# A change to a kernel

A Trainium2 kernel in raw Bass. Each change is traced through the code before it is run; then its result is given, and at the end why.

## The inputs

From the reference program:

~~~python
D_MODEL = 1024
BATCH = 1
SEQ = 512
DEPTH = 2
DEC_BATCH = 8
DEC_SEQ = 8
PAST_LEN = 2048
PAGE_SIZE = 128
HEAD_DIM = 64
MIX_WIDTH = 3 * D_MODEL // 4
MEM_WIDTH = D_MODEL - MIX_WIDTH
MEM_HEADS = MEM_WIDTH // HEAD_DIM
N_MEM = 256
N_HEADS = MIX_WIDTH // HEAD_DIM
KV_HEADS = 4
GROUP = N_HEADS // KV_HEADS
KV_WIDTH = KV_HEADS * HEAD_DIM
CONV_WIDTH = 3
CMP_BLOCK = 32
CMP_STRIDE = 16
SEL_BLOCK = 64
N_SEL = 16
WINDOW = 512
ROT_DIM = HEAD_DIM // 4
ROPE_THETA = 500000.0
NORM_EPS = 1e-6
FORCE_BONUS = 1e4
Q_BLOCK = 64
N_CONV_LAYERS = (DEPTH + 1) // 2
N_NSA_LAYERS = DEPTH // 2
CONV_SPLITS = (MEM_WIDTH, MEM_WIDTH, MIX_WIDTH, MIX_WIDTH, MIX_WIDTH, MIX_WIDTH)
NSA_SPLITS = (MEM_WIDTH, MEM_WIDTH, MIX_WIDTH) + (KV_WIDTH,) * 6 + (3 * N_HEADS, MIX_WIDTH)
CONV_IN = sum(CONV_SPLITS)
NSA_IN = sum(NSA_SPLITS)
kernel_name = 'hybrid_shortconv_nsa_memory_decoder_step'
_drawn_inputs = setup_inputs
def setup_inputs(seed: int = 0) -> dict:
    key = jax.random.key(seed)
    ks = jax.random.split(key, 24)
    f32 = jnp.float32
    n_pages = PAST_LEN // PAGE_SIZE
    n_used = DEC_BATCH * n_pages
    n_pool = n_used + max(1, n_used // 4)
    w_keep = min(WINDOW, PAST_LEN)
    def nrm(k, shape, s=1.0):
        return s * jax.random.normal(k, shape, f32)
    page_table = jax.random.permutation(ks[6], n_pool)[:n_used].reshape(DEC_BATCH, n_pages).astype(jnp.int32)
    return {
        'x_prompt': nrm(ks[0], (BATCH, SEQ, D_MODEL)),
        'x_sample': nrm(ks[1], (DEC_BATCH, DEC_SEQ, D_MODEL)),
        'mem_prompt': nrm(ks[2], (BATCH, N_MEM, D_MODEL)),
        'cache_mem_kv': nrm(ks[3], (DEPTH, DEC_BATCH, N_MEM, 2, MEM_HEADS, HEAD_DIM)),
        'cache_cmp_kv': nrm(ks[4], (N_NSA_LAYERS, n_pool, PAGE_SIZE, 2, KV_HEADS, HEAD_DIM)),
        'cache_sel_kv': nrm(ks[5], (N_NSA_LAYERS, n_pool, PAGE_SIZE, 2, KV_HEADS, HEAD_DIM)),
        'page_table': page_table,
        'state_conv': nrm(ks[7], (N_CONV_LAYERS, DEC_BATCH, CONV_WIDTH - 1, MIX_WIDTH)),
        'state_win_kv': nrm(ks[8], (N_NSA_LAYERS, DEC_BATCH, w_keep, 2, KV_HEADS, HEAD_DIM)),
        'norm_g': 1.0 + nrm(ks[9], (DEPTH, D_MODEL), 0.1),
        'final_norm_g': 1.0 + nrm(ks[10], (D_MODEL,), 0.1),
        'mem_norm_g': 1.0 + nrm(ks[11], (DEPTH, D_MODEL), 0.1),
        'w_mem_kv': nrm(ks[12], (DEPTH, D_MODEL, 2 * MEM_WIDTH), D_MODEL ** -0.5),
        'w_in_conv': nrm(ks[13], (N_CONV_LAYERS, D_MODEL, CONV_IN), D_MODEL ** -0.5),
        'conv_w': nrm(ks[14], (N_CONV_LAYERS, CONV_WIDTH, MIX_WIDTH), CONV_WIDTH ** -0.5),
        'w_in_nsa': nrm(ks[15], (N_NSA_LAYERS, D_MODEL, NSA_IN), D_MODEL ** -0.5),
        'cmp_pos_w': (CMP_BLOCK ** -0.5) * (1.0 + nrm(ks[16], (N_NSA_LAYERS, 2, CMP_BLOCK, HEAD_DIM), 0.2)),
        'cmp_phi': nrm(ks[17], (N_NSA_LAYERS, 2, HEAD_DIM, HEAD_DIM), HEAD_DIM ** -0.5),
        'w_out': nrm(ks[18], (DEPTH, D_MODEL, D_MODEL), D_MODEL ** -0.5),
    }
def setup_inputs(seed=0):
    import zlib
    import numpy as np
    out = dict(_drawn_inputs(seed))
    spreads = {}
    factors = {'cache_sel_kv': 4.319}
    for name, (base, spread) in spreads.items():
        noise = np.random.default_rng([zlib.crc32(name.encode()), seed]).standard_normal(out[name].shape)
        drawn = base * np.exp(spread * noise) if base else spread * noise
        out[name] = jnp.asarray(drawn.astype(out[name].dtype))
    for name, factor in factors.items():
        out[name] = (out[name] * factor).astype(out[name].dtype)
    return out
~~~

## The kernel

This version passes the check below. Parts that the changes do not touch are left out, as marked.

~~~python
from contextlib import ExitStack
import numpy as np
import concourse.bass as bass
from concourse import mybir
F32 = mybir.dt.float32
I32 = mybir.dt.int32
ALU = mybir.AluOpType
ACT = mybir.ActivationFunctionType
AX = mybir.AxisListType.X
D = 1024
KD = D // 128
SEQ = 512
NB, NT = 8, 8
NS = NB * NT
PT = SEQ // 128
# ... lines 16 to 69 left out
for _n, _w in [("ident", 128), ("causal", 128), ("cmp_add", 128), ("cmp_mul", 128), ("same_gt", 128),
# ... lines 71 to 96 left out
    else:
        NSA_WORK += [(_n, "full", t, (t,)) for t in range(TT)]
C0_BLOCKS = 4
SILUS = 8
MEM_TURNS = [("k", 0), ("k", 1), ("p", 0), ("p", 1), ("k", 2), ("k", 3), ("p", 2), ("p", 3), ("k", 4), ("k", 5),
             ("p", 4), ("p", 5), ("s", 0), ("p", 6), ("p", 7), ("k", 6), ("k", 7), ("s", 1), ("s", 2), ("s", 3)]
def mem_taker(kind, i):
    return "A" if kind == "k" or i % 2 else "D"
# ... lines 105 to 110 stand in the diff
    def value(self, each, plus, base=0):
        rest = base + each * self.n + plus
        if isinstance(self.i, int):
            return self.i * self.per * each + rest
        assert rest > 0
        return self.i * (self.per * each) + rest
    def at(self, stride, plus=0):
        return self.i * (self.per * stride) + (self.n * stride + plus)
class Links:
# ... lines 120 to 126 left out
    def link(self, ins):
        self.did(ins)
        self.settle()
# ... lines 130 to 134 left out
def build(nc, I, O):
    ctx = ExitStack()
    with ctx:
# ... lines 138 to 141 left out
        PS = ctx.enter_context(nc.psum_tensor("PS", [128, 8, 512], F32))
        gates_dram = nc.dram_tensor("gates_scratch", [NS, 36], F32, kind="Internal").ap()
# ... lines 144 to 176 left out
        P1.append(at(20992, 1280).rearrange("p (t c) -> p t c", t=TT))
# ... lines 178 to 194 left out
        QT = at(26112, 3072).rearrange("p (r g c) -> p r g c", r=3, g=2)
# ... lines 196 to 213 left out
        SP = [at(2560 * n, 2560) for n in range(3)]
        PT_ = [at(13312 + 2560 * n, 2560) for n in range(2)]
        FUT = at(7680, 512)
        CSP = at(12288, 512)
        CPT = at(12800, 512)
# ... lines 219 to 300 left out
        pa_s, pa_m, pa_p, pa_n, pa_t, pa_ca, pa_cd, pa_v, pa_mix = [
            sem("pa_" + n) for n in ("scored", "max", "probs", "normed", "p_turned", "copied_act", "copied_dve",
                                     "values", "mixed")]
        pc_s, pc_m, pc_p, pc_n, pc_t, pc_c = [
            sem("pc_" + n) for n in ("scored", "shifted", "probs", "normed", "p_turned", "copied")]
# ... lines 306 to 341 left out
            return 2 * (x % 2) + gg
        def p_blocks(b):
            if b < 2:
                return [(b, ti, 0, 128 * ti) for ti in range(PT)]
            if b < 4:
                return [(b - 2, ti, 1, 128 * (ti - 1)) for ti in range(1, PT)] + [(b - 2, 3, 3, 384)]
            return [(gg, ti, 2, 256 * gg + 128 * (ti - 2)) for gg in range(2) for ti in (2, 3)]
        def p_column(gg, j):
# ... lines 350 to 356 stand in the diff
        def mem_turn(kind, i):
            return MEM_TURNS.index((kind, i))
        def mem_bank(kind, i):
            return 4 + mem_turn(kind, i) % 2
        def mem_took(l, n):
            who = mem_taker(*MEM_TURNS[n])
            each = [mem_taker(*w) for w in MEM_TURNS]
            return mt_a if who == "A" else mt_d, l * each.count(who) + each[:n + 1].count(who)
# ... lines 365 to 393 left out
        def _(sp):
# ... lines 395 to 502 left out
            sp.wait_ge(pa_t, BANKS_OF_P * (UNITS - 2))
            quad_load(sp, 0, 2, range(2), sa_lo)
            sp.wait_ge(pa_t, BANKS_OF_P * (UNITS - 1))
            quad_load(sp, 0, 3, range(2), sa_lo)
            sp.wait_ge(pa_s, PT * UNITS)
# ... lines 508 to 537 left out
        def _(pool):
# ... lines 539 to 607 left out
            pool.wait_ge(pa_t, BANKS_OF_P * (UNITS - 2))
            quad_load(pool, 0, 2, range(2, 4), sa_hi)
            pool.wait_ge(pa_t, BANKS_OF_P * (UNITS - 1))
# ... lines 611 to 621 left out
        def _(act):
# ... lines 623 to 650 left out
            for l in range(2):
                for m in range(2):
                    act.wait_ge(product, 2 * l + m + 1)
                    nc.scalar.copy(MKV[l][:, m, :], PS[:, 2 * l + m, :]).then_inc(kv_taken, 1)
            for l in range(2):
                act.wait_ge(kt_turned, l + 1)
                nc.scalar.copy(KTm[l].rearrange("p g m -> p (g m)"), PS[:, 4 + l, :]).then_inc(kt_taken, 1)
# ... lines 658 to 668 left out
            def copy_rows(b):
                for r in range(2):
                    act.wait_ge(cp_sum, 2 * b + r + 1)
                    nc.scalar.copy(CR[r], PS[:, 6 + r, :]).then_inc(cp_rows, 1)
# ... lines 673 to 676 left out
            def keep_blocks(b):
                act.wait_ge(cp_phi, b + 1)
                nc.scalar.copy(KC[:, :, b, 0:NC], PS[:, 7, 0:256].rearrange("p (g n) -> p g n", g=2)[:, :, 0:NC])
                nc.scalar.copy(VC[0:NC, b, :], PS[0:NC, 7, 256:512]).then_inc(cp_took, 1)
            for c in range(CT):
# ... lines 682 to 691 left out
                nc.scalar.copy(Cb[:, 384:576], PS[:, 4, 0:192]).then_inc(c_copied, 1)
# ... lines 693 to 707 left out
            def mem_act(l):
# ... lines 709 to 714 left out
                def exps(n):
                    T, pr = l * PT + n, n % 2
                    act.wait_ge(ma_m, 2 * (T + 1))
                    if n >= 2:
                        act.wait_ge(ma_t, 2 * (T - 1))
                    for h in range(4):
                        nc.scalar.activation(Pm[pr][:, h, :], PS[:, 2 * pr + h % 2, 256 * (h // 2):256 * (h // 2) + 256],
                                             ACT.Exp, bias=rs(60 + 8 * pr + h, 61 + 8 * pr + h),
                                             accum_out=rs(76 + 8 * pr + h, 77 + 8 * pr + h)).then_inc(ma_p, 1)
                def keys(b):
# ... lines 725 to 727 left out
                    nc.scalar.copy(KTb[l][b % 4].rearrange("p g m -> p (g m)"), PS[:, mem_bank("k", b), :]).then_inc(mt_a, 1)
                def probs(i):
                    n, g = i // 2, i % 2
                    act.wait_ge(ma_t, 2 * PT * l + i + 1)
                    nc.scalar.copy(PTm[l][g][:, :, 128 * n:128 * n + 128],
# ... lines 733 to 742 left out
                def sample_probs(p):
# ... lines 744 to 746 left out
                    nc.scalar.copy(SPTm[l][p % 2], PS[:, mem_bank("s", p), :]).then_inc(mt_a, 1)
                exps(0)
                keys(0)
                keys(1)
                exps(1)
# ... lines 752 to 754 left out
                exps(2)
                sample_exps(0)
                probs(3)
                exps(3)
# ... lines 759 to 781 left out
            for e, (n, kind, i, banks) in enumerate(NSA_WORK):
                c = CHUNK_ORDER[n]
                act.wait_ge(product, PBASE[B_N] + e + 1)
                if kind == "gate":
# ... lines 786 to 789 left out
                elif kind == "half":
                    if i < PT:
                        ins = nc.scalar.copy(P1[c][:, i, :], PS[:, i, 0:256])
                    else:
                        nc.scalar.copy(P1[c][0:NS, i, 0:128], PS[0:NS, i, 0:128])
                        ins = nc.scalar.copy(P1[c][0:NS, i, 128:256], PS[NS:128, i, 0:128])
                elif i < PT:
                    ins = nc.scalar.copy(P1[c][:, i, :], PS[:, i, :])
                else:
                    nc.scalar.copy(P1[c][0:NS, i, 0:256], PS[0:NS, i, 0:256])
                    ins = nc.scalar.copy(P1[c][0:NS, i, 256:512], PS[NS:128, i, 0:256])
# ... lines 801 to 815 left out
            for j in range(10):
                act.wait_ge(r_turned, j + 1)
                if j < 6:
                    nc.scalar.activation(QT[:, j // 2, j % 2, :], PS[:, j % 4, :], ACT.Copy, scale=-SCALE).then_inc(r_took, 1)
                else:
                    K = (KTs, KTw)[(j - 6) // 2]
                    nc.scalar.copy(K[:, j % 2, :], PS[:, j % 4, :]).then_inc(r_took, 1)
            act.wait_ge(cp_sum, PAGE_TILES // 2 + PT)
            nc.scalar.copy(CRp[0:NCP, :], PS[0:NCP, 2, :]).then_inc(cp_rows, 1)
            act.wait_ge(cp_turned, NB + 1)
            nc.scalar.copy(BLp[:, :, 0:NCP], PS[:, 3, :].rearrange("p (s c) -> p s c", s=4)[:, :, 0:NCP]
# ... lines 827 to 829 left out
            for gg in range(2):
                nc.scalar.copy(KCp[64 * gg:64 * gg + 64, :, 32 * gg:32 * gg + NCP],
                               PS[64 * gg:64 * gg + 64, 5, 0:256].rearrange("p (g n) -> p g n", g=2)[:, :, 0:NCP])
            for h in range(KVH):
                ins = nc.scalar.copy(VCp[32 * h:32 * h + NCP, h // 2, 64 * (h % 2):64 * (h % 2) + 64],
                                     PS[0:NCP, 5, 256 + 64 * h:320 + 64 * h])
            ins.then_inc(cp_took, 1)
            def cmp_exps(r):
                act.wait_ge(pc_m, r + 1)
                nc.scalar.activation(CSP, CSP, ACT.Exp, scale=-1.0).then_inc(pc_p, 1)
            def cmp_copy(r):
# ... lines 841 to 847 stand in the diff
                ti = KEY_TILES[0][i]
                nk, o = 128 * (ti + 1), KEY_TILES[1][ti]
                act.wait_ge(pa_m, 4 * u + i + 1)
                for gg in range(2):
                    S = SP[u % 3][:, 1280 * gg + o:1280 * gg + o + nk]
                    c = 4 * gg + ti
                    ins = nc.scalar.activation(S, S, ACT.Exp, bias=unit_stats(u, "max")[:, c:c + 1], scale=-1.0,
                                               accum_out=unit_stats(u, "sum")[:, c:c + 1])
                ins.then_inc(pa_p, 1)
            def copies(u, b):
                g = BANKS_OF_P * u + b
# ... lines 859 to 872 stand in the diff
                copies(u, 2)
                exps(u + 2, 1)
                exps(u + 2, 2)
                exps(u + 2, 3)
                if u % 4 == 1 and u // 4 < 2:
                    cmp_exps(u // 4 + 1)
                if u % 4 == 3 and u // 4 < 2:
                    cmp_copy(u // 4 + 1)
            def front(t, prev):
                def took(first, last):
                    for j in range(first, last):
                        act.wait_ge(sa_ft, t.value(10, j + 1, base=START.sa_ft))
                        if j < 8:
                            nc.scalar.copy(skv(t.at(1), j // 2)[:, 2 * (j % 2):2 * (j % 2) + 2, 0:256],
                                           PS[:, 6 + j % 2, :].rearrange("p (q c) -> p q c", q=2)).then_inc(sa_fa, 1)
                        else:
                            nc.scalar.copy(SWKT[:, j - 8, :], PS[:, 6 + j % 2, :]).then_inc(sa_fa, 1)
# ... lines 890 to 913 left out
            def back(t, fronts):
                for j in range(0, 6, 2):
                    act.wait_ge(sa_bt, t.value(6, j + 1, base=START.sa_bt))
                    act.wait_ge(sa_used, t.value(6, j - 1, base=START.sa_used))
                    nc.scalar.copy(SPT[0], PS[:, 6, :].rearrange("p (s c) -> p s c", s=4)).then_inc(sa_ba, 1)
# ... lines 919 to 925 left out
        def _(pe):
            def mm(out, lhsT, rhs, start=True, stop=True):
                return nc.tensor.matmul(out, lhsT, rhs, start=start, stop=stop, skip_group_check=True)
            def turn(out, in_):
                return nc.tensor.transpose(out, in_, ident[0:in_.shape[0], 0:in_.shape[0]])
            pe.wait_ge(const_in, 48)
            def norm_turns(first, count):
                for j in range(first, first + count):
                    pe.wait_ge(scaled, j + 1)
                    for half in range(2):
# ... lines 936 to 938 left out
                        for k in range(4):
                            ins = turn(PS[:, n % 4, 128 * k:128 * k + 128],
# ... lines 941 to 944 left out
            for l in range(2):
                pe.wait_ge(w_in[l], 16)
                for m in range(2):
                    for k in range(KD):
                        ins = mm(PS[:, 2 * l + m, :], memT[l][:, k, 128 * m:128 * m + 128], W[l][:, k, :],
                                 k == 0, k == KD - 1)
                    ins.then_inc(product, 1)
            for l in range(2):
                pe.wait_ge(kv_taken, 2 * (l + 1))
                for g in range(2):
                    for m in range(2):
                        ins = turn(PS[:, 4 + l, 256 * g + 128 * m:256 * g + 128 * m + 128],
                                   MKV[l][:, m, 128 * g:128 * g + 128])
                ins.then_inc(kt_turned, 1)
            def chunk(src, Wb, taken, beside=None):
                for t in range(TT):
                    if taken is not None:
                        pe.wait_ge(*taken(t))
                    for k in range(KD):
                        if t < PT:
                            ins = mm(PS[:, t, :], src[:, k, 128 * t:128 * t + 128], Wb[:, k, :], k == 0, k == KD - 1)
                        else:
                            for h in range(2):
                                ins = mm(PS[64 * h:64 * h + 64, t, 0:256], src[:, k, SEQ:SEQ + NS],
# ... lines 969 to 976 left out
            for i in range(C0_BLOCKS):
                for k in range(KD):
                    mm(PS[:, 2 * i, 0:384], W[0][:, k, 128 * i:128 * i + 128], HT[:, k, 0:384], k == 0, k == KD - 1)
                    ins = mm(PS[:, 2 * i + 1, 0:192], W[0][:, k, 128 * i:128 * i + 128], HT[:, k, 384:576], k == 0,
# ... lines 981 to 983 left out
            def sums(A, Bp, p, tiles, per, name, out):
                n, o = per * tiles, per * (tiles - 1 - p)
                mm(out, C(name)[:, o:o + n], A, p == 0, False)
                mm(out, C(name)[:, o + 1:o + 1 + n], Bp, False, p == tiles - 1).then_inc(cp_sum, 1)
            def turn_blocks(rows, bank, nch):
                for s in range(4):
                    ins = turn(PS[:, bank, 128 * s:128 * s + nch], rows[0:nch, 128 * s:128 * s + 128])
                ins.then_inc(cp_turned, 1)
            def phi(BL, bank, nch):
                for g in range(2):
                    mm(PS[:, bank, 128 * g:128 * g + nch], S("phi_k"), BL[:, g, 0:nch])
                for g in range(2):
                    ins = mm(PS[0:nch, bank, 256 + 128 * g:384 + 128 * g], BL[:, 2 + g, 0:nch], S("phi_v"))
                ins.then_inc(cp_phi, 1)
            def page_sums(T):
# ... lines 999 to 1006 left out
                for tp in range(2):
                    for m in range(2):
                        p = 64 * tp + 32 * m
                        ins = mm(PS[p:p + 32, 6 + r, :], C("chunk4")[:, o:o + 32], rows_of(T - 1 + tp)[m])
# ... lines 1011 to 1047 left out
            def mem_pe(l):
# ... lines 1049 to 1052 left out
                def scores(n):
                    T, pr = l * PT + n, n % 2
                    if n >= 2:
                        pe.wait_ge(ma_p, 4 * (T - 1))
                    for h in range(4):
                        o = 64 * (h % 2)
                        ins = mm(PS[:, 2 * pr + h % 2, 256 * (h // 2):256 * (h // 2) + 256],
                                 MQT[l][o:o + 64, h // 2, 128 * n:128 * n + 128], KTm[l][o:o + 64, h // 2, :])
                    ins.then_inc(ma_s, 1)
# ... lines 1062 to 1070 left out
                def values(g):
                    pe.wait_ge(*mem_took(l, mem_turn("p", 6 + g)))
                    if g == 0:
                        pe.wait_ge(ma_p, 4 * PT * (l + 1))
                    for m in range(2):
                        for hh in range(2):
                            h = 256 + 128 * g + 64 * hh
                            ins = mm(PS[64 * hh:64 * hh + 64, g, :], MKV[l][:, m, h:h + 64], PTm[l][g][:, 2 * hh + m, :],
                                     m == 0, m == 1)
                    ins.then_inc(ma_o, 1)
# ... lines 1081 to 1101 left out
                def sample_turns(p):
                    pe.wait_ge(ms_p, NB // 2 * l + p + 1)
                    bank_free("s", p)
                    for i in range(2):
                        for m in range(2):
                            c = 128 * (2 * i + m)
                            ins = turn(PS[:, mem_bank("s", p), c:c + 128], SPs[l][(2 * p + i) % 4][:, 128 * m:128 * m + 128])
                    ins.then_inc(ms_t, 1)
                def sample_values(p):
# ... lines 1111 to 1113 left out
                    for i in range(2):
                        b = 2 * p + i
                        pe.wait_ge(ms_vin[b % 4], 32 * l + 16 * (b // 4 + 1))
                        for m in range(2):
                            for h in range(4):
                                c = 128 * (2 * i + m) + 32 * h
                                ins = mm(PS[32 * h:32 * h + 32, 2, 64 * b:64 * b + 64], SPTm[l][p % 2][:, c:c + 32],
                                         MCv[b % 4][:, m, 64 * h:64 * h + 64], m == 0, m == 1)
                    ins.then_inc(ms_o, 1)
                scores(0)
                scores(1)
# ... lines 1125 to 1128 left out
                scores(2)
# ... lines 1130 to 1134 left out
                scores(3)
# ... lines 1136 to 1146 left out
                values(0)
                values(1)
# ... lines 1149 to 1157 left out
                for b in range(NB):
                    ins = turn(PS[0:HD, 4 + b // 4, 128 * (b % 4):128 * (b % 4) + 128], SOm[l][:, b, :])
# ... lines 1160 to 1180 left out
            for e, (n, kind, i, banks) in enumerate(NSA_WORK):
# ... lines 1182 to 1189 left out
                for k in range(KD):
                    first, last = k == 0, k == KD - 1
                    if kind == "gate":
                        o = 128 * i if CHUNK_ORDER[n] == 0 else 256 + 128 * (i - 2) if i < 4 else 128 * (i - 4)
                        mm(PS[:, banks[0], 0:384], W[w][:, k, o:o + 128], HT[:, k, 0:384], first, last)
                        ins = mm(PS[:, banks[1], 0:192], W[w][:, k, o:o + 128], HT[:, k, 384:576], first, last)
                    else:
                        wide = 512 if kind == "full" else 256
                        if i < PT:
                            ins = mm(PS[:, i, 0:wide], HT[:, k, 128 * i:128 * i + 128], W[w][:, k, 0:wide], first, last)
                        else:
                            for h in range(2):
                                ins = mm(PS[64 * h:64 * h + 64, i, 0:wide // 2], HT[:, k, SEQ:SEQ + NS],
# ... lines 1203 to 1206 left out
            for j in range(TT):
                for k in range(KD):
                    ins = mm(PS[:, 5, 36 * j:36 * j + 36], HT[:, k, 128 * j:128 * j + 128], Wg[:, k, :], k == 0, k == KD - 1)
# ... lines 1210 to 1216 left out
            for j in range(10):
                if j >= 4:
                    pe.wait_ge(r_took, j - 3)
                for t in range(PT):
# ... lines 1221 to 1225 left out
                    ins = turn(PS[:, j % 4, 128 * t:128 * t + 128], src)
                ins.then_inc(r_turned, 1)
            for j in range(6):
                r, g = j // 2, j % 2
                src = P1[1 + r // 2][0:NS, PT, 256 * (r % 2) + 128 * g:256 * (r % 2) + 128 * g + 128]
                ins = turn(PS[:, 6, 64 * j:64 * j + 64], src)
            ins.then_inc(r_turned, 1)
            for j in range(4):
                src = P1[3 + j // 2][0:NS, PT, 256 + 128 * (j % 2):384 + 128 * (j % 2)]
                ins = turn(PS[:, 7, 64 * j:64 * j + 64], src)
            ins.then_inc(r_turned, 1)
            pe.wait_ge(r_took, 10)
            for p in range(PT):
                pe.wait_ge(cp_ra, NB * NTL + p + 1)
                pe.wait_ge(cp_rb, NB * NTL + p + 1)
                sums(PA[p % 2], PB[p % 2], p, PT, 8, "chunk", PS[0:8 * PT, 2, :])
            pe.wait_ge(cp_rows, 2 * NB + 1)
            turn_blocks(CRp, 3, NCP)
# ... lines 1244 to 1261 stand in the diff
                    return
                r, gp, s = unit(u)
                x, ti = 4 * u + i, KEY_TILES[0][i]
                nk = 128 * (ti + 1)
                if x >= 2:
                    pe.wait_ge(pa_m, x - 1)
                for gg in range(2):
                    o = 64 * gg
                    ins = mm(PS[:, score_bank(x, gg), 0:nk], QT[o:o + 64, r, gp, 128 * ti:128 * ti + 128],
                             (KTs, KTw)[s][o:o + 64, gp, 0:nk])
                ins.then_inc(pa_s, 1)
# ... lines 1273 to 1283 stand in the diff
                if s == 0:
                    pe.wait_ge(pc_c, r + 1)
# ... lines 1286 to 1293 stand in the diff
                        ins = mm(PS[64 * gg:64 * gg + 64, 6, 128 * j:512], P1[4 + s][:, j, h:h + 64],
                                 PT_[u % 2][:, c:c + n], False, s == 1 and j == PT - 1)
                ins.then_inc(pa_v, 1)
# ... lines 1297 to 1321 stand in the diff
                pe.wait_ge(sa_ba, t.value(3, -3, base=START.sa_ba))
                pe.wait_ge(sa_bd, t.value(3, -3, base=START.sa_bd))
                for j in range(10):
                    if j >= 2:
                        pe.wait_ge(sa_fa if FRONT[j - 2] == "A" else sa_fd, front_value(t, j - 2))
                    if j < 8:
                        if j % 2 == 0:
                            places = 2 if j else 3
                            pe.wait_ge(sa_lo[j // 2][number % places], 32 * (number // places + 1))
                            pe.wait_ge(sa_hi[j // 2][number % places], 32 * (number // places + 1))
                        for q in range(2):
                            for g in range(2):
                                ins = turn(PS[:, 6 + j % 2, 256 * q + 128 * g:256 * q + 128 * g + 128],
                                           skv(number, j // 2)[:, 2 * (j % 2) + q, 128 * g:128 * g + 128])
                    else:
                        if j == 8:
                            pe.wait_ge(sa_w[number % 3], 16 * (number // 3 + 1))
                        for p in range(4):
                            ins = turn(PS[:, 6 + j % 2, 128 * p:128 * p + 128], SWI[number % 3][:, p, 128 * (j - 8):128 * (j - 7)])
                    ins.then_inc(sa_ft, 1)
                    if j == 1:
                        pe.wait_ge(sa_new, t.value(1, 0))
                        for g in range(2):
                            ins = mm(PS[:, 5, 0:NC], QZ[:, g, number, :],
                                     KC[:, g, bass.ds(t.at(1), 1), 0:NC].rearrange("p a n -> p (a n)"), g == 0, g == 1)
                        ins.then_inc(sa_cs, 1)
                    if j == 7:
                        pe.wait_ge(sa_cn, t.value(1, 1))
                        mm(PS[:, 5, 384:384 + NC], C("same_gt"), SPC[n][:, 0:NC]).then_inc(sa_imp, 1)
            def out_turn(number):
                pe.wait_ge(sa_mix, number)
                turn(PS[0:HD, 1, 0:128], SO).then_inc(sa_y, 1)
            def middle(t):
# ... lines 1355 to 1360 left out
                def four(lower, upper):
                    for gp in range(2):
                        for o, parts in ((0, lower), (1, upper)):
                            g, p = 2 * gp + o, 64 * o
                            for bank, c, w, K in parts:
                                ins = mm(PS[32 * g:32 * g + 32, bank, c:c + w],
                                         QZ[p:p + 64, gp, number, 32 * g:32 * g + 32], K(p, gp))
# ... lines 1368 to 1371 left out
                def part(c):
                    return [(c, 0, 512, lambda p, gp: skv(number, c)[p:p + 64, :, 128 * gp:128 * gp + 128])]
                def new(s):
                    return 5, 128 + 64 * s, 64, lambda p, gp: Kn[p:p + 64, s, gp, :]
                both([(4, 0, 512, lambda p, gp: SWKT[p:p + 64, gp, :])], [new(0), new(1)]).then_inc(sa_part, 1)
# ... lines 1377 to 1381 left out
            def back(t, fronts):
# ... lines 1383 to 1391 left out
                def turns(j):
                    if j < 2:
                        pe.wait_ge(sa_fa, t.value(FRONT.count("A"), FRONT.count("A") * fronts + j - 1))
                    pe.wait_ge(sa_ba if j % 2 == 0 else sa_bd, t.value(3, j // 2, base=START.sa_ba))
                    for q, (p, _, _, _, _) in enumerate(tiles[4 * j:4 * j + 4]):
                        ins = turn(PS[0:p.shape[1], 6 + j % 2, 128 * q:128 * q + 128], p)
                    ins.then_inc(sa_bt, 1)
                pe.wait_ge(sa_p, t.value(3, 2, base=START.sa_p))
                turns(0)
                pe.wait_ge(sa_p, t.value(3, 3, base=START.sa_p))
                for j in range(6):
                    if j < 5:
                        turns(j + 1)
                    pe.wait_ge(sa_ba if j % 2 == 0 else sa_bd, t.value(3, j // 2 + 1, base=START.sa_ba))
                    for q, (p, v, out, first, last) in enumerate(tiles[4 * j:4 * j + 4]):
                        for g in range(KVH):
                            ins = mm(out[32 * g:32 * g + 32], SPT[j % 2][0:p.shape[1], q, 32 * g:32 * g + 32],
# ... lines 1409 to 1419 left out
        def _(dve):
            lk = Links(dve, dve_links)
            tt, tcopy, ts = nc.vector.tensor_tensor, nc.vector.tensor_copy, nc.vector.tensor_scalar
# ... lines 1423 to 1429 left out
            def take_h(j, outs):
                for half in range(2):
                    n = 2 * j + half
                    dve.wait_ge(h_turned, n + 1)
                    for dst, g in outs:
                        ins = tt(dst[:, 4 * half:4 * half + 4, :],
# ... lines 1436 to 1440 left out
            lk.link(nc.vector.memset(at(25856, 256), 0.0))
            for r in range(2):
                for tp in range(2):
                    for m in range(2):
# ... lines 1445 to 1447 left out
                        ins = tcopy(SEL[r][p:p + 32, first + skip:first + 32], ident[p:p + 32, p + skip:p + 32])
# ... lines 1449 to 1455 left out
            def page_tile(T):
# ... lines 1457 to 1461 left out
                tt(tile_view(made[0]), tile_view(PG[T % 2]), tile_pos("tile_pos0"), ALU.mult).then_inc(cp_a, 1)
                tt(tile_view(made[1]), tile_view(PG[T % 2]), tile_pos("tile_pos1"), ALU.mult).then_inc(cp_b, 1)
                dve.wait_ge(cp_a, T + 1)
                tt(made[0][:, 0:1024], made[0][:, 0:1024], made[0][:, 1024:2048], ALU.add).then_inc(cp_half, 1)
                dve.wait_ge(cp_b, T + 1)
                tt(made[1][:, 0:1024], made[1][:, 0:1024], made[1][:, 1024:2048], ALU.add).then_inc(cp_half, 1)
# ... lines 1468 to 1470 left out
                tt(rows[0], made[0][:, 0:512], made[0][:, 512:1024], ALU.add).then_inc(cp_ra, 1)
                dve.wait_ge(cp_half, 2 * T + 2)
                tt(rows[1], made[1][:, 0:512], made[1][:, 512:1024], ALU.add).then_inc(cp_rb, 1)
# ... lines 1474 to 1480 left out
            for c in range(CT):
# ... lines 1482 to 1501 left out
                tcopy(CS[:, 18 * c:18 * c + 2], Up[:, 512:514]).then_inc(state_kept, 1)
# ... lines 1503 to 1516 left out
                tt(Y[:, 384:576], Y[:, 384:576], PS[:, 5, 0:192], ALU.mult).then_inc(b_used, 1)
# ... lines 1518 to 1525 left out
            def mem_dve(l, YT):
# ... lines 1527 to 1531 left out
                lk.link(nc.vector.memset(QZm[l], 0.0))
                tcopy(QZm[l][:, :, :, 0:NT], MQT[l][:, :, SEQ:SEQ + NS].rearrange("p g (b t) -> p g b t", b=NB)
# ... lines 1534 to 1541 left out
                def norm(n):
                    T, pr = l * PT + n, n % 2
                    w = rs(92 + 4 * pr, 96 + 4 * pr)
                    dve.wait_ge(ma_p, 4 * (T + 1))
                    lk.link(nc.vector.reciprocal(w, rs(76 + 8 * pr, 80 + 8 * pr)))
                    for h in range(4):
                        ins = ts(Pm[pr][:, h, :], Pm[pr][:, h, :], w[:, h:h + 1], None, ALU.mult)
                    ins.then_inc(ma_n, 1)
                def probs(i):
                    n, g = i // 2, i % 2
                    dve.wait_ge(ma_t, 2 * PT * l + i + 1)
                    tcopy(PTm[l][g][:, :, 128 * n:128 * n + 128],
# ... lines 1554 to 1558 left out
                def sample_probs(p):
# ... lines 1560 to 1562 left out
                    tcopy(SPTm[l][p % 2], PS[:, mem_bank("s", p), :]).then_inc(mt_d, 1)
                def gated(g):
                    dve.wait_ge(ma_o, 2 * l + g + 1)
                    tt(YT[:, g, 0:SEQ], PS[:, g, :], MGT[l][:, g, 0:SEQ], ALU.mult).then_inc(ma_done, 1)
                maxes(0)
                maxes(1)
                norm(0)
                probs(0)
                maxes(2)
                norm(1)
# ... lines 1573 to 1575 left out
                norm(2)
# ... lines 1577 to 1579 left out
                norm(3)
# ... lines 1581 to 1587 left out
                lk.link(nc.vector.reciprocal(rs(104, 112), rs(104, 112)))
                dve.wait_ge(ms_o, NB // 2 * (l + 1))
                tt(SOm[l], PS[:, 2, :].rearrange("p (b d) -> p b d", b=NB), bc(rs(104, 112), HD), ALU.mult).then_inc(ms_n, 1)
                dve.wait_ge(ms_y, l + 1)
                for h in range(4):
                    o, g = 64 * (h % 2), h // 2
                    ins = tt(YT[o:o + 64, g, SEQ:SEQ + NS].rearrange("p (b t) -> p b t", b=NB),
# ... lines 1595 to 1598 left out
            def add_out(first, l):
                for n in range(2):
                    for t in range(TT):
# ... lines 1602 to 1604 left out
                        if t < PT:
                            xs = X[:, t, 512 * n:512 * n + 512]
                            tt(xs, xs, PS[:, t, :], ALU.add).then_inc(out_added, 1)
                        else:
                            for h in range(2):
                                xs = X[0:NS, t, 512 * n + 256 * h:512 * n + 256 * h + 256]
                                ins = tt(xs, xs, PS[NS * h:NS * h + NS, t, 0:256], ALU.add)
# ... lines 1612 to 1614 left out
            def finish(t):
# ... lines 1616 to 1619 left out
                lk.link(nc.vector.reciprocal(q, q))
# ... lines 1621 to 1640 left out
            for g in range(KVH):
                o, gp = 64 * (g % 2), g // 2
                for r in range(GRP):
                    ins = ts(QZ[o:o + 64, gp, :, 32 * g + 8 * r:32 * g + 8 * r + 8],
                             PS[o:o + 64, 6, 64 * (2 * r + gp):64 * (2 * r + gp) + 64].rearrange("p (b t) -> p b t", b=NB),
# ... lines 1646 to 1648 left out
            tcopy(Kn.rearrange("p s g n -> p (s g n)"), PS[:, 7, 0:256]).then_inc(r_spread, 2)
            for p in range(PT):
                if p >= 2:
                    dve.wait_ge(cp_sum, PAGE_TILES // 2 + p - 1)
                tt(heads(PA[p % 2][:, 0:256]), heads(P1[2][:, p, 256:512]), row_pos("pos0", 0), ALU.mult)
                tt(heads(PA[p % 2][:, 256:512]), heads(P1[3][:, p, 0:256]), row_pos("pos0", 1), ALU.mult
# ... lines 1655 to 1659 left out
            lk.did(nc.vector.memset(FUT[:, 0:384], 0.0))
            lk.link(ts(FUT[:, 384:512], C("causal"), -1.0, None, ALU.mult))
            def each(ap):
                return ap.rearrange("p (t g n) -> p t g n", t=PT, g=KVH)
            def seen(name):
                return C(name).rearrange("p (t n) -> p t n", t=PT).unsqueeze(2).to_broadcast([128, PT, KVH, 32])
            def cmp_shift(r):
                low = rs(300, 316).rearrange("p (t g) -> p t g", t=PT)
# ... lines 1668 to 1674 stand in the diff
                total, w = [rs(o, o + 16).rearrange("p (t g) -> p t g", t=PT) for o in (316, 332)]
                dve.wait_ge(pc_p, r + 1)
                lk.link(tt(each(CSP), each(CSP), seen("cmp_mul"), ALU.mult))
                lk.link(nc.vector.tensor_reduce(total, each(CSP), AX, ALU.add))
                lk.link(ts(w, total, 1e-30, None, ALU.max))
                lk.link(nc.vector.reciprocal(w, w))
                lk.link(tt(w, w, Gate[:, 0:PT, 4 * r:4 * r + 4], ALU.mult))
                tt(each(CSP), each(CSP), bc(w, 32), ALU.mult).then_inc(pc_n, 1)
            def lows(u, i):
                if u >= UNITS:
                    return
                x, ti = 4 * u + i, KEY_TILES[0][i]
                nk, o = 128 * (ti + 1), KEY_TILES[1][ti]
                dve.wait_ge(pa_s, x + 1)
                if u >= 3:
                    dve.wait_ge(pa_t, BANKS_OF_P * (u - 2))
                    dve.wait_ge(pa_n, 2 * (u - 2))
                for gg in range(2):
                    c = 4 * gg + ti
                    ins = causal_add(SP[u % 3][:, 1280 * gg + o:1280 * gg + o + nk], PS[:, score_bank(x, gg), 0:nk],
                                     FUT[:, 512 - nk:512], 1.0, 3e38, ALU.add, ALU.min, unit_stats(u, "max")[:, c:c + 1])
                ins.then_inc(pa_m, 1)
            def norm(u):
                if u >= UNITS:
                    return
                r, gp, s = unit(u)
                w = unit_stats(u, "weight")
                w3 = w.rearrange("p (g t) -> p g t", g=2)
                c = 12 * (s + 1) + 4 * r + 2 * gp
                dve.wait_ge(pa_p, 4 * (u + 1))
                lk.link(ts(w, unit_stats(u, "sum"), 1e-30, None, ALU.max))
                lk.link(nc.vector.reciprocal(w, w))
                lk.link(tt(w3, w3, Gate[:, 0:PT, c:c + 2].rearrange("p t g -> p g t"), ALU.mult))
                for gg in range(2):
                    for ti in range(PT):
                        o = 1280 * gg + KEY_TILES[1][ti]
                        S = SP[u % 3][:, o:o + 128 * (ti + 1)]
                        ins = ts(S, S, w[:, 4 * gg + ti:4 * gg + ti + 1], None, ALU.mult)
                    ins.then_inc(pa_n, 1)
            def copies(u, b):
                g = BANKS_OF_P * u + b
# ... lines 1716 to 1733 stand in the diff
                if u >= 2 and u % 2 == 0:
                    mix(u // 2 - 1)
                copies(u, 3)
                lows(u + 2, 2)
                lows(u + 2, 3)
                copies(u, 4)
                if u % 4 == 1 and u // 4 < 2:
                    cmp_shift(u // 4 + 1)
                if u % 4 == 2 and u // 4 < 2:
                    cmp_norm(u // 4 + 1)
            mix(5)
            def front(t, prev):
                n = t.n % 2
                def took(j):
                    dve.wait_ge(sa_ft, t.value(10, j + 1, base=START.sa_ft))
                    tcopy(skv(t.at(1), j // 2)[:, 2 * (j % 2):2 * (j % 2) + 2, 0:256], PS[:, 6 + j % 2, :].rearrange("p (q c) -> p q c", q=2)
                          ).then_inc(sa_fd, 1)
                def cmp_max():
                    dve.wait_ge(sa_cs, t.value(1, 1))
# ... lines 1753 to 1759 left out
                lk.link(ts(rs(155, 156), rs(141, 142), 1e-30, None, ALU.max))
                lk.link(nc.vector.reciprocal(rs(155, 156), rs(155, 156)))
# ... lines 1762 to 1765 left out
                lk.link(tcopy(SIMP[:, 1:1 + NC], PS[:, 5, 384:384 + NC]))
                lk.link(tt(SCH, SIMP[:, 1:129], SIMP[:, 0:128], ALU.add))
                lk.link(nc.vector.tensor_reduce(SSC[:, 0:NSB - 1], SCH.rearrange("p (n c) -> p n c", c=4), AX, ALU.add))
                lk.link(tt(SS2[:, 0:NSB], SSC[:, 0:NSB], C("forced")[:, 0:NSB], ALU.add))
                for k in range(2):
                    step_dve()
                    lk.link(nc.vector.max(SM8, SS2[:, 0:NSB]))
                    step_dve()
                    lk.link(nc.vector.match_replace(SS2[:, 0:NSB], SM8, SS2[:, 0:NSB], -1.0))
                ts(SMB[:, 0:NSB], SS2[:, 0:NSB], 0.0, NEG, ALU.is_ge, ALU.mult).then_inc(sa_mask, 1)
            def masks(t, cmp_max):
# ... lines 1777 to 1781 left out
                lk.did(tcopy(SNM, cst[:, bass.ds(t.at(-NT, CONST["new_add"][0] + NT * (NB - 1)), 64)]))
                lk.link(tt(PS[:, 4, 0:8], PS[:, 4, 0:8], C("win_add"), ALU.add))
# ... lines 1784 to 1786 left out
                lk.link(nc.vector.tensor_reduce(rs(147, 148), PS[:, 4, :], AX, ALU.max))
# ... lines 1788 to 1806 left out
            def back(t, fronts):
                def took(j):
# ... lines 1809 to 1811 left out
                    tcopy(SPT[1][:, 0:k, :], PS[:, 7, 0:128 * k].rearrange("p (s c) -> p s c", s=k)).then_inc(sa_bd, 1)
                took(1)
                dve.wait_ge(sa_p, t.value(3, 3, base=START.sa_p))
                lk.link(tt(rs(153, 154), rs(153, 154), rs(154, 155), ALU.add))
                lk.link(ts(rs(156, 158), rs(152, 154), 1e-30, None, ALU.max))
                lk.link(nc.vector.reciprocal(rs(156, 158), rs(156, 158)))
                gr = Grow[:, bass.ds(t.at(1), 1), :].squeeze(1)
                lk.did(tcopy(rs(170, 173), gr))
                lk.link(tt(rs(158, 160), rs(156, 158), gr[:, 1:3], ALU.mult))
# ... lines 1821 to 1823 left out
                lk.link(ts(SO, PS[:, 1, 0:HD], rs(170, 171), None, ALU.mult))
                took(5)
                dve.wait_ge(sa_used, t.value(6, 6, base=START.sa_used))
                lk.link(stt(SO, PS[:, 1, HD:2 * HD], rs(159, 160), SO, ALU.mult, ALU.add))
                stt(SO, PS[:, 0, 0:HD], rs(158, 159), SO, ALU.mult, ALU.add).then_inc(sa_mix, 1)
                dve.wait_ge(sa_y, t.value(1, 1, base=START.sa_y))
                for g in range(KVH):
                    o, gp = 64 * (g % 2), g // 2
                    ins = tcopy(HT[o:o + 64, 2 + gp:7 + gp:2, bass.ds(t.at(NT, SEQ), NT)],
# ... lines 1833 to 1840 left out
            lk.link(nc.vector.memset(SSC, 0.0))
            sample_phase(front, middle, back)
            dve.wait_ge(sa_done, START.sa_done + NB)
            tt(HT[:, 2:8, SEQ:SEQ + NS], HT[:, 2:8, SEQ:SEQ + NS], ZT[:, :, SEQ:SEQ + NS], ALU.mult).then_inc(sz_done, 1)
# ... lines 1845 to 1852 left out
def pair_value(t, each):
    return t.i * each + (t.n // 2 + 1) * each
def constants():
# ... lines 1856 to 1863 left out
    seen = (16 * np.arange(32)[None, None, :] + 31 <= q_pos).reshape(128, 128)
    put("cmp_add", np.where(seen, 0.0, NEG))
    put("cmp_mul", seen)
# ... lines 1867 to 1947 left out
~~~

## The check

Each version is built for the chip and then run in the instruction-level simulator with its race detector on. The run must end, and the outputs must be finite and agree with the reference within bounds. A version can fail by a data race, a semaphore race, a deadlock, NaN or inf, wrong values, a read of memory that it has not written, or a refusal by the build. The simulator fills memory that was never written with NaN and refuses most reads of bytes that still belong to an earlier tile.

## Change 1, to the kernel above

~~~diff
--- before.py
+++ after.py
@@ -105,6 +105,16 @@
 KEY_TILES = [(3, 2, 1, 0), (0, 128, 384, 768)]
 UNITS = 2 * GRP * 2
 BANKS_OF_P = 5
+ACT_COPIES = 3
+P_USERS = [("cmp_scores", 0)]
+for _u in range(UNITS):
+    P_USERS += [("turns", BANKS_OF_P * _u + _b) for _b in range(BANKS_OF_P)]
+    if _u in (0, 3, 7):
+        P_USERS.append(("cmp_turns", (_u + 1) // 4))
+    if _u in (1, 4):
+        P_USERS.append(("cmp_scores", 1 + _u // 4))
+def p_bank(*user):
+    return (4, 5, 7)[P_USERS.index(user) % 3]
 class Turn:
     def __init__(self, i, n, per):
         self.i, self.n, self.per = i, n, per
@@ -350,7 +360,14 @@
             return (512 * gg, 1024 + 512 * gg, 2048 + 256 * gg, 1408 + 512 * gg)[j]
         def copied(g):
             u, b = g // BANKS_OF_P, g % BANKS_OF_P
-            return (pa_ca, 3 * u + b + 1) if b < 3 else (pa_cd, 2 * u + b - 2)
+            rest = BANKS_OF_P - ACT_COPIES
+            return (pa_ca, ACT_COPIES * u + b + 1) if b < ACT_COPIES else (pa_cd, rest * u + b - ACT_COPIES + 1)
+        def p_released(*user):
+            i = P_USERS.index(user)
+            if i < 3:
+                return None
+            kind, n = P_USERS[i - 3]
+            return {"turns": lambda: copied(n), "cmp_scores": lambda: (pc_m, n + 1), "cmp_turns": lambda: (pc_c, n + 1)}[kind]()
         def unit_stats(u, what):
             o = 200 + 32 * (u % 3) + {"max": 0, "sum": 8, "weight": 16}[what]
             return rs(o, o + 8)
@@ -841,7 +858,7 @@
                 act.wait_ge(pc_t, r + 1)
                 if r:
                     act.wait_ge(pa_v, 4 * r - 1)
-                nc.scalar.copy(CPT, PS[:, 7, :]).then_inc(pc_c, 1)
+                nc.scalar.copy(CPT, PS[:, p_bank("cmp_turns", r), :]).then_inc(pc_c, 1)
             def exps(u, i):
                 if u >= UNITS:
                     return
@@ -859,14 +876,21 @@
                 act.wait_ge(pa_t, g + 1)
                 if u >= 2:
                     act.wait_ge(pa_v, u - 1)
-                nc.scalar.copy(PT_[u % 2][:, 512 * b:512 * b + 512], PS[:, 4 + g % 2, :]).then_inc(pa_ca, 1)
+                nc.scalar.copy(PT_[u % 2][:, 512 * b:512 * b + 512], PS[:, p_bank("turns", g), :]).then_inc(pa_ca, 1)
             for i in range(PT):
                 exps(0, i)
             cmp_exps(0)
+            copies(0, 0)
+            copies(0, 1)
             for i in range(PT):
                 exps(1, i)
+            for b in range(2, ACT_COPIES):
+                copies(0, b)
+            exps(2, 0)
             cmp_copy(0)
-            for u in range(UNITS):
+            for i in range(1, PT):
+                exps(2, i)
+            for u in range(1, UNITS):
                 copies(u, 0)
                 copies(u, 1)
                 exps(u + 2, 0)
@@ -1244,18 +1268,22 @@
             pe.wait_ge(cp_cols, NB + 1)
             phi(BLp, 5, NCP)
             pe.wait_ge(cp_took, NB + 1)
+            def p_turn(*user):
+                if p_released(*user):
+                    pe.wait_ge(*p_released(*user))
+                return p_bank(*user)
             def cmp_scores(r):
-                if r:
-                    pe.wait_ge(pc_c, r)
+                bank = p_turn("cmp_scores", r)
                 for ti in range(PT):
                     for gp in range(2):
-                        ins = mm(PS[:, 7, 128 * ti + 64 * gp:128 * ti + 64 * gp + 64], QT[:, r, gp, 128 * ti:128 * ti + 128],
+                        ins = mm(PS[:, bank, 128 * ti + 64 * gp:128 * ti + 64 * gp + 64], QT[:, r, gp, 128 * ti:128 * ti + 128],
                                  KCp[:, gp, :])
                 ins.then_inc(pc_s, 1)
             def cmp_turns(r):
                 pe.wait_ge(pc_n, r + 1)
+                bank = p_turn("cmp_turns", r)
                 for ti in range(PT):
-                    ins = turn(PS[:, 7, 128 * ti:128 * ti + 128], CSP[:, 128 * ti:128 * ti + 128])
+                    ins = turn(PS[:, bank, 128 * ti:128 * ti + 128], CSP[:, 128 * ti:128 * ti + 128])
                 ins.then_inc(pc_t, 1)
             def scores(u, i):
                 if u >= UNITS:
@@ -1273,11 +1301,10 @@
             def turns(u, b):
                 g = BANKS_OF_P * u + b
                 pe.wait_ge(pa_n, 2 * u + (1 if b in (0, 2) else 2))
-                if g >= 2:
-                    pe.wait_ge(*copied(g - 2))
+                bank = p_turn("turns", g)
                 for gg, ti, j, c in p_blocks(b):
                     o = 1280 * gg + KEY_TILES[1][ti] + 128 * j
-                    ins = turn(PS[:, 4 + g % 2, c:c + 128], SP[u % 3][:, o:o + 128])
+                    ins = turn(PS[:, bank, c:c + 128], SP[u % 3][:, o:o + 128])
                 ins.then_inc(pa_t, 1)
             def values(u):
                 r, gp, s = unit(u)
@@ -1286,8 +1313,8 @@
                     if u:
                         pe.wait_ge(pa_mix, u // 2)
                     mm(PS[:, 6, :], VCp[:, gp, :], CPT, True, False)
-                pe.wait_ge(pa_ca, 3 * (u + 1))
-                pe.wait_ge(pa_cd, 2 * (u + 1))
+                pe.wait_ge(pa_ca, ACT_COPIES * (u + 1))
+                pe.wait_ge(pa_cd, (BANKS_OF_P - ACT_COPIES) * (u + 1))
                 for j in range(PT):
                     for gg in range(2):
                         h, c, n = 128 * gp + 64 * gg, p_column(gg, j), 512 - 128 * j
@@ -1297,25 +1324,35 @@
             for i in range(PT):
                 scores(0, i)
             cmp_scores(0)
-            for i in range(PT):
-                scores(1, i)
+            scores(1, 0)
+            scores(1, 1)
+            turns(0, 0)
+            turns(0, 1)
+            scores(1, 2)
+            scores(1, 3)
+            turns(0, 2)
+            turns(0, 3)
+            scores(2, 0)
+            scores(2, 1)
+            turns(0, 4)
             cmp_turns(0)
-            for u in range(UNITS):
+            scores(2, 2)
+            scores(2, 3)
+            for u in range(1, UNITS):
                 turns(u, 0)
                 turns(u, 1)
                 scores(u + 2, 0)
                 scores(u + 2, 1)
-                if u:
-                    values(u - 1)
+                values(u - 1)
                 turns(u, 2)
                 turns(u, 3)
                 scores(u + 2, 2)
                 scores(u + 2, 3)
                 turns(u, 4)
-                if u % 4 == 0 and u // 4 < 2:
-                    cmp_scores(u // 4 + 1)
-                if u % 4 == 3 and u // 4 < 2:
-                    cmp_turns(u // 4 + 1)
+                if u in (1, 4):
+                    cmp_scores(1 + u // 4)
+                if u in (3, 7):
+                    cmp_turns((u + 1) // 4)
             values(UNITS - 1)
             def front(t, prev):
                 n, number = t.n % 2, t.at(1)
@@ -1668,7 +1705,7 @@
                 dve.wait_ge(pc_s, r + 1)
                 if r:
                     dve.wait_ge(pc_t, r)
-                lk.link(tt(each(CSP), each(PS[:, 7, :]), seen("cmp_add"), ALU.subtract))
+                lk.link(tt(each(CSP), each(PS[:, p_bank("cmp_scores", r), :]), seen("cmp_add"), ALU.subtract))
                 lk.link(nc.vector.tensor_reduce(low, each(CSP), AX, ALU.min))
                 tt(each(CSP), each(CSP), bc(low, 32), ALU.subtract).then_inc(pc_m, 1)
             def cmp_norm(r):
@@ -1716,18 +1753,25 @@
                 dve.wait_ge(pa_t, g + 1)
                 if u >= 2:
                     dve.wait_ge(pa_v, u - 1)
-                tcopy(PT_[u % 2][:, 512 * b:512 * b + 512], PS[:, 4 + g % 2, :]).then_inc(pa_cd, 1)
+                tcopy(PT_[u % 2][:, 512 * b:512 * b + 512], PS[:, p_bank("turns", g), :]).then_inc(pa_cd, 1)
             def mix(p):
                 dve.wait_ge(pa_v, 2 * (p + 1))
                 tt(HT[:, 2 + p, 0:SEQ], PS[:, 6, :], ZT[:, p, 0:SEQ], ALU.mult).then_inc(pa_mix, 1)
             for i in range(PT):
                 lows(0, i)
             cmp_shift(0)
+            norm(0)
             for i in range(PT):
                 lows(1, i)
-            norm(0)
+            copies(0, 3)
             cmp_norm(0)
-            for u in range(UNITS):
+            norm(1)
+            lows(2, 0)
+            lows(2, 1)
+            copies(0, 4)
+            lows(2, 2)
+            lows(2, 3)
+            for u in range(1, UNITS):
                 norm(u + 1)
                 lows(u + 2, 0)
                 lows(u + 2, 1)
~~~

### Trace

1. The diff, hunk by hunk.
   - Module level: `ACT_COPIES = 3`, `P_USERS`, and `p_bank`, which rotates PSUM banks 4, 5, 7.
   - Helpers: `copied` is rewritten with `ACT_COPIES`, and `p_released` names the wait for the user three places earlier.
   - ACT: `cmp_copy` and `copies` read `p_bank`. Unit 0 is peeled, and the loop starts at 1.
   - PE: `cmp_scores`, `cmp_turns` and `turns` take banks through `p_turn`. The wait on `pc_c` in `cmp_scores` and the wait on `copied(g - 2)` go. Unit 0 is peeled. `cmp_scores(1)` is issued in u=1 and `cmp_scores(2)` in u=4. `cmp_turns` stays at u=3 and u=7.
   - DVE: `cmp_shift` and `copies` read `p_bank`. Unit 0 is peeled, with `norm(0)` earlier. The tail of the DVE loop is untouched.

2. The numbers in `P_USERS`. UNITS is 12. Index 0 is cmp_scores 0. Indices 1-5 are turns 0-4, and 6 is cmp_turns 0. Indices 7-11 are turns 5-9, and 12 is cmp_scores 1. Indices 13-17 are turns 10-14, 18-22 are turns 15-19, and 23 is cmp_turns 1. Indices 24-28 are turns 20-24, 29 is cmp_scores 2, and 30-34 are turns 25-29. Indices 35-39 are turns 30-34, 40-44 are turns 35-39, and 45 is cmp_turns 2. The PE issue order is the same: `u in (1, 4)` gives cmp_scores 1 and 2, and `u in (3, 7)` gives cmp_turns 1 and 2.

3. Does `copied` keep its values? With rest = 2, g=3 gives `pa_cd` 2*0+3-3+1 = 1, and g=4 gives 2. The old form gave 2u+b-2, which is 1 and 2. They agree.

4. First use of the three banks. Is bank 4 free when `cmp_scores(0)` writes it earlier than `turns(0, 0)` did? The last users of bank 4 are the PE turns of `SOm` in the second memory phase, which DVE reads for its gating. The PE has since waited on `cp_ra`, incremented by later DVE work, and VectorE is strict FIFO. Bank 5 held `phi(BLp, 5, NCP)`, closed by `pe.wait_ge(cp_took, NB + 1)`. Bank 7 held the K rows read by the `Kn` copy on DVE. The PE waits on `cp_ra`, incremented by later DVE work, and `cmp_scores(0)` used that bank before under the same waits. Some lines in between are left out, but no printed line speaks against these banks.

5. The peeled unit 0 on three queues.
   - PE: `scores(0, *)`, `cmp_scores(0)`, `scores(1, 0..1)` with `pa_m` 3 and 4. All are met by `lows(0, *)`.
   - DVE: `cmp_shift(0)` needs `pc_s` 1. `norm(0)` needs `pa_p` 4, given by ACT's `exps(0, *)`.
   - PE: `turns(0, 0)` writes bank 5 and `turns(0, 1)` bank 7. `scores(1, 2..3)` need `pa_m` 5 and 6 from `lows(1, 0..1)`. `turns(0, 2)`, index 3, bank 4, needs `pc_m` 1. `turns(0, 3)`, index 4, needs `pa_ca` 1, given by ACT's `copies(0, 0)`.
   - DVE: `copies(0, 3)` needs `pa_t` 4, `cmp_norm(0)` needs `pc_p` 1, and `norm(1)` needs `pa_p` 8.
   - PE: `scores(2, 0..1)` need `pa_m` 7 and 8. `turns(0, 4)` needs `pa_ca` 2. `cmp_turns(0)` needs `pc_n` 1 and `pa_ca` 3.
   - ACT: `exps(2, 0)` needs `pa_m` 9, which `lows(2, 0)` gives after `pa_s` 9. `cmp_copy(0)` needs `pc_t` 1.
   
   Every wait has a producer ahead of it, so unit 0 finishes.

6. Trip u=1. `turns(1, 0)`, index 7, waits for `pa_cd` 1, and index 8 for `pa_cd` 2. `turns(1, 2)`, index 9, waits for `pc_c` 1. `cmp_scores(1)`, index 12, bank 4, waits on `copied(7)`, which is `pa_ca` 6, given by ACT's `copies(1, 2)`. On DVE, u=1 ends with `cmp_shift(1)`, needing `pc_s` 2 and `pc_t` 1. The latter protects CSP, whose last reader was `cmp_turns(0)`. The next user of bank 4 is index 15, turns 12 (u=2, b=2), waiting for `pc_m` 2. DVE raised that at the end of u=1, before its own `copies(2, 3)`. This trip closes.

7. Trip u=3. `cmp_turns(1)` is index 23, bank 7, and waits on `copied(17)`, `pa_ca` 12, from ACT's `copies(3, 2)`. `cmp_copy(1)` needs `pa_v` 3, and `values(2)` runs in PE trip 3. Index 26, turns 22, waits for `pc_c` 2. ACT gives it at the end of its u=3 trip, whose `exps(5, *)` depend on scores that the PE issued before `turns(3, 4)`. No cycle forms here.

8. Trip u=4. `cmp_scores(2)` is index 29, 29 % 3 = 2, bank 7. It waits on index 26, `copied(22)`, `pa_ca` 15, given by `copies(4, 2)`. It runs and raises `pc_s` to 3. When does DVE consume it? `if u % 4 == 1 and u // 4 < 2: cmp_shift(u // 4 + 1)` puts `cmp_shift(2)` at u=5, after `copies(u, 4)`. So the scores are written in trip 4 and read at the end of DVE's trip 5.

9. PE trip u=5. `turns(5, 0)` is index 30 and `turns(5, 1)` index 31, in banks 4 and 5, both free. `turns(5, 2)` is g=27, index 32, bank 7. Its release is `P_USERS[29]`, cmp_scores 2, which gives `(pc_m, 3)`. The only increment of `pc_m` is the last line of `cmp_shift`. Two have run, so the value is 2 and the PE stops with `pa_t` = 27 (g 0 to 26).

10. DVE trip u=5. The order is `norm(6)`, `lows(7, 0)`, `lows(7, 1)`, `copies(5, 3)`, `lows(7, 2)`, `lows(7, 3)`, `copies(5, 4)`, `cmp_shift(2)`. `copies(5, 3)` has g=28 and executes `dve.wait_ge(pa_t, g + 1)`, so it needs 29. Only `turns` raises `pa_t`, and turns 27 and 28 sit behind the PE wait of step 9. Could `cmp_shift(2)` overtake? VectorE is strict FIFO and the wait stands on its own stream, so it cannot. ACT cannot help either: its `copies(5, 2)` waits for `pa_t` 28.

11. Why the old order did not meet this: `cmp_scores` had bank 7 and turns had banks 4 and 5, so no turn ever waited on `pc_m`. The new rotation adds that edge, and only the second early issue (u=4 against a shift at u=5) closes a cycle.

12. Remaining places. SP reuse keeps `pa_t` 5(u-2) and `pa_n` 2(u-2) in `lows`. PT_ reuse keeps `pa_v` u-1. ACT and DVE may read PSUM, and all the banks used are whole ones.

13. Weighing: the ring PE `turns(5, 2)` → `pc_m` 3 → DVE `cmp_shift(2)` → behind `copies(5, 3)` → `pa_t` 29 → PE `turns(5, 3)` does not depend on timing. No earlier race or wrong access was found. The forecast is a deadlock in unit 5.

Verdict before the run: it deadlocks (chance of passing: 3 in 100).

### Result

The version deadlocked.

~~~text
DeadlockException: Deadlock detected!
simulate(): machine quiescent with 13 timeline(s) still parked — deadlock:
  Core 0: PE waits for DVE, DVE waits for PE.
  Core 0: PE is stuck at I-7527 (Matmult, kernel.py:954): pc_shifted (Sem193) is 2 and must be >= 3. DVE I-11104 (TensorTensor, kernel.py:1710) would add 1, but comes 17 instructions after I-11083, where DVE is stuck.
  Core 0: DVE is stuck at I-11083 (EventSemaphore, just before kernel.py:1756): pa_p_turned (Sem187) is 27 and must be >= 29. PE I-7530 (Matmult, kernel.py:954) would add 1, but comes 3 instructions after I-7527, where PE is stuck; 32 more instructions would add to it.
  Core 0: PL is stuck at I-3168 (TensorLoad, kernel.py:399): pa_p_turned (Sem187) is 27 and must be >= 50. PE I-7530 (Matmult, kernel.py:954) would add 1, but comes 3 instructions after I-7527, where PE is stuck; 32 more instructions would add to it.
  Core 0: ACT is stuck at I-4677 (EventSemaphore, just before kernel.py:879): pa_p_turned (Sem187) is 27 and must be >= 28. PE I-7530 (Matmult, kernel.py:954) would add 1, but comes 3 instructions after I-7527, where PE is stuck; 32 more instructions would add to it.
  Core 0: SP is stuck at I-2103 (
~~~

## Trying a fix

Steps 8 to 10 found this ring: PE needs `pc_shifted` 3 but holds 2, while DVE needs `pa_p_turned` 29 but holds 27. The DVE tail missed the `cmp_scores(2)` move. Running `cmp_shift(2)` in trip 4 supplies the release and keeps the early issue and bank rotation.

~~~diff
--- before.py
+++ after.py
@@ -1782,6 +1782,6 @@
                 lows(u + 2, 3)
                 copies(u, 4)
-                if u % 4 == 1 and u // 4 < 2:
-                    cmp_shift(u // 4 + 1)
+                if u in (1, 4):
+                    cmp_shift(1 + u // 4)
                 if u % 4 == 2 and u // 4 < 2:
                     cmp_norm(u // 4 + 1)
~~~

In trip 4 `cmp_shift(2)` waits for `pc_s` 3, which PE raises after `pa_ca` 15, and for `pc_t` 2 from trip 3. Neither needs later DVE work, so `pc_m` reaches 3 before `turns(5, 2)` needs it. CSP is free, and ACT and `cmp_norm(2)` still follow. The last cmp user, index 45, waits on `pa_ca` 24 and closes. The remaining risk is a hidden race in left-out lines or the later phase's use of bank 7, which `values(11)` should cover. Chance of passing: 90 in 100.

The patched version passed the check.

The run confirms that unit 5 and everything behind it complete with race-free, correct outputs; the patched version was not run on a chip. The try's sentence that the DVE tail missed a move of `cmp_scores(2)` is wrong: `u % 4 == 0` already placed that call in trip 4 before the change, which moved only `cmp_scores(1)`, from trip 0 to trip 1. What is new is that `turns(5, 2)` shares bank 7 with `cmp_scores(2)` and so waits for `pc_m` 3. The patch cures the fault and keeps the rotation and the early `cmp_scores(2)`. It gives up the trip of slack between those scores and their shift: the DVE now waits for `pc_s` 3 ahead of `norm(6)`. The other place to mend, `cmp_scores(2)` moved to trip 5 with `P_USERS` to match, would give up that early issue (not run).

## Why change 1 failed

The rule: a wait on an in-order queue can be met only if its producer does not stand behind a wait on what the blocked instruction, or one after it, produces. It comes from the code's waits and the Trainium skill's PSUM page, which calls VectorE's queue strict FIFO. Before the change, bank 7 was kept apart from the turns. The skill's page on hangs lists unsatisfiable semaphore waits as a cause, so a chip would hang too (not run).

The trace in hindsight. The forecast was right, and by the real cause: steps 8 to 10 decided it, and they hold against the message. Step 4 rested partly on left-out lines between the last printed uses of banks 4, 5 and 7 and their first use in the rotation. The run got past that point to unit 5, and the patched version, which keeps those banks, passed, so the simulator raised no objection there. The closures of units 0, 1 and 3 in steps 5 to 7 agree with both counters' values at the stop.

To carry over. When PSUM banks are pooled in a rotation, each writer waits on the consumer of the user one round earlier. For every such pair, check that the consumer comes, in its own engine's queue, before any wait that needs that writer or a later one, directly or through another engine, and check each loop condition at every trip it selects, not only the first.
